# A change to a kernel

A Trainium2 kernel in Tile. Each change is traced through the code before it is run; then its result is given, and at the end why.

## The inputs

From the reference program:

~~~python
D_MODEL = 1024
BATCH = 1
SEQ = 1024
DEPTH = 1
N_META = 16
BLOCK = 128
META_PAD = BLOCK - N_META
RET_HEADS = 4
RET_DK = D_MODEL // 8
RET_DV = D_MODEL // 4
DIFF_HEADS = 8
DIFF_HD = D_MODEL // 16
DIFF_VD = 2 * DIFF_HD
CONV_WIDTH = D_MODEL
CONV_K = 3
N_BRANCH = 3
BRANCH_W = D_MODEL
D_FF = 4 * D_MODEL
EPS = 1e-6
NEG_INF = -1e30
IN_WIDTHS = (RET_HEADS * RET_DK, RET_HEADS * RET_DK, RET_HEADS * RET_DV, RET_HEADS * RET_DV,
             2 * DIFF_HEADS * DIFF_HD, 2 * DIFF_HEADS * DIFF_HD, DIFF_HEADS * DIFF_VD,
             CONV_WIDTH, CONV_WIDTH, CONV_WIDTH, N_BRANCH * D_MODEL)
D_IN = sum(IN_WIDTHS)
kernel_name = "hybrid_retention_diffattn_shortconv_block"
_drawn_inputs = setup_inputs
def setup_inputs(seed: int = 0) -> dict:
    key = jax.random.key(seed)
    ks = jax.random.split(key, 13)
    nrm = jax.random.normal
    f32 = jnp.float32
    return {
        "x": nrm(ks[0], (BATCH, SEQ, D_MODEL), f32),
        "meta_tokens": nrm(ks[1], (N_META, D_MODEL), f32),
        "norm1_w": 1.0 + 0.02 * nrm(ks[2], (DEPTH, D_MODEL), f32),
        "w_in": nrm(ks[3], (DEPTH, D_MODEL, D_IN), f32) * D_MODEL ** -0.5,
        "conv_w": nrm(ks[4], (DEPTH, CONV_K, CONV_WIDTH), f32) * CONV_K ** -0.5,
        "diff_lambda": 0.1 * nrm(ks[5], (DEPTH, 4, DIFF_HD), f32),
        "diff_subln_w": 1.0 + 0.02 * nrm(ks[6], (DEPTH, DIFF_VD), f32),
        "w_branch": nrm(ks[7], (DEPTH, N_BRANCH, BRANCH_W, D_MODEL), f32) * BRANCH_W ** -0.5,
        "w_out": nrm(ks[8], (DEPTH, D_MODEL, D_MODEL), f32) * D_MODEL ** -0.5,
        "norm2_w": 1.0 + 0.02 * nrm(ks[9], (DEPTH, D_MODEL), f32),
        "w_up": nrm(ks[10], (DEPTH, D_MODEL, D_FF), f32) * D_MODEL ** -0.5,
        "w_down": nrm(ks[11], (DEPTH, D_FF, D_MODEL), f32) * D_FF ** -0.5,
        "final_norm_w": 1.0 + 0.02 * nrm(ks[12], (D_MODEL,), f32),
    }
def setup_inputs(seed=0):
    import zlib
    import numpy as np
    out = dict(_drawn_inputs(seed))
    spreads = {}
    factors = {'diff_subln_w': 7.148, 'norm2_w': 3.545, 'final_norm_w': 2.875}
    for name, (base, spread) in spreads.items():
        noise = np.random.default_rng([zlib.crc32(name.encode()), seed]).standard_normal(out[name].shape)
        drawn = base * np.exp(spread * noise) if base else spread * noise
        out[name] = __import__('jax').numpy.asarray(drawn.astype(out[name].dtype))
    for name, factor in factors.items():
        out[name] = (out[name] * factor).astype(out[name].dtype)
    return out
~~~

## The kernel

This version passes the check below. Parts that the changes do not touch are left out, as marked.

~~~python
import math
from contextlib import ExitStack
import numpy as np
import concourse.bacc as bacc
import concourse.bass as bass
import concourse.tile as tile
from concourse import mybir
from concourse._compat import with_exitstack
from concourse.bass_utils import run_bass_kernel_spmd
F32 = mybir.dt.float32
F32R = mybir.dt.float32r
I32 = mybir.dt.int32
AF = mybir.ActivationFunctionType
ALU = mybir.AluOpType
P = 128
D = 1024
SEQ = 1024
META = 16
T = SEQ + META
KT = D // P
FF = 4 * D
EPS = 1e-6
NEG = -1e30
LAM_INIT = 0.8 - 0.6 * math.exp(-0.3 * 0)
RH = 4
DH = 8
G_RQ, G_RK, G_RV, G_RG = 0, 4, 8, 16
G_DQ, G_DK, G_DV = 24, 32, 40
G_CB, G_CC, G_CX, G_GATE = 48, 56, 64, 72
CH_ALL = ((0, 348), (348, 346), (694, 346))
CH_TOK = ((META, 512), (META + 512, 512))
CH_CONV = ((META - 2, 342), (META + 340, 342), (META + 682, 342))
V_N1, V_N2, V_FN, V_CONV, V_SUB = 0, 8, 16, 24, 48
# ... lines 34 to 39 stand in the diff
    for i in range(k):
        w = -(-(n - c) // (k - i))
        w += w % 2
        w = min(w, n - c)
        out.append((c, w))
        c += w
    return out
@with_exitstack
def trunk_kernel(ctx: ExitStack, tc, x, w_in, w_branch, w_out, w_up, w_down, vecs, lam_in, consts, y):
    nc = tc.nc
    PSUM = bass.MemoryType.PSUM
    cp = ctx.enter_context(tc.tile_pool(name="cp", bufs=1))
    wp = ctx.enter_context(tc.tile_pool(name="wp", bufs=3))
    sp = ctx.enter_context(tc.tile_pool(name="sp", bufs=1))
    sm = ctx.enter_context(tc.tile_pool(name="sm", bufs=6))
    ps = ctx.enter_context(tc.tile_pool(name="ps", bufs=1, space=PSUM))
    dp = ctx.enter_context(tc.tile_pool(name="dp", bufs=1, space=bass.MemoryType.DRAM))
    SLOTS = {"H": 16, "A": 6, "Q": 4, "B": 4, "S": 2, "C": 8, "t2": 7, "R": 1}
    PSB = {"mm": 3, "s": 2, "t": 2, "o": 1}
    uid = [0]
    def slot(tag, shape, dt=F32):
        uid[0] += 1
        return sp.tile(shape, dt, tag=tag, bufs=SLOTS[tag], name=f"{tag}{uid[0]}")
    def bank(tag):
        uid[0] += 1
        return ps.tile([P, 512], F32, tag=tag, bufs=PSB[tag], name=f"p{tag}{uid[0]}")
    def small(shape, tag, dt=F32, bufs=4):
        uid[0] += 1
        return sm.tile(shape, dt, tag=tag, bufs=bufs, name=f"{tag}{uid[0]}")
    def dram(shape):
        uid[0] += 1
        return dp.tile(shape, F32, tag=f"d{uid[0]}", name=f"d{uid[0]}")
    v = nc.vector
    a = nc.scalar
    def f32(ap):
# ... lines 75 to 87 stand in the diff
    def rt(col, h, n=P):
# ... lines 89 to 97 stand in the diff
        a.copy(out=hi, in_=src)
        (eng or v).tensor_tensor(out=lo, in0=src, in1=f32(hi), op=ALU.subtract)
    HW = D // 2
    def weights(src, tag=None):
        out = []
        with tc.high_priority():
            for z in range(2):
                uid[0] += 1
                raw = wp.tile([P, HW], F32, tag="raw", name=f"raw{uid[0]}")
                nc.sync.dma_start(out=raw, in_=src[:, z * HW:(z + 1) * HW])
                if tag is None:
                    hi = wp.tile([P, HW], F32R, tag="whi", name=f"whi{uid[0]}")
                    lo = wp.tile([P, HW], F32R, tag="wlo", name=f"wlo{uid[0]}")
                else:
                    both = slot(tag, [P, 2, HW], F32R)
                    hi, lo = both[:, 0], both[:, 1]
                split(raw, hi, lo, nc.gpsimd)
                out.append((hi, lo))
        return out
    def kstep(pt, wt, xs, i, c0, w, start, stop):
        hi, lo = wt[i // 4]
        s = slice((i % 4) * P, (i % 4 + 1) * P)
        xh, xl = xs[i]
        nc.tensor.matmul(pt, lhsT=hi[:, s], rhs=xh[:, c0:c0 + w], start=start, stop=False)
        nc.tensor.matmul(pt, lhsT=hi[:, s], rhs=xl[:, c0:c0 + w], start=False, stop=False)
        nc.tensor.matmul(pt, lhsT=lo[:, s], rhs=xh[:, c0:c0 + w], start=False, stop=stop)
    def gemm(wt, xs, c0, w, tag="mm"):
        pt = bank(tag)[:, 0:w]
        n = len(xs)
        for i in range(n):
            kstep(pt, wt, xs, i, c0, w, i == 0, i == n - 1)
        return pt
    def gemm2(wt, xs):
        pts = [bank("mm") for _ in range(2)]
        n = len(xs)
        for i in range(n):
            for j in range(2):
                kstep(pts[j], wt, xs, i, j * 512, 512, i == 0, i == n - 1)
        return pts
    def rstd_from(ssq, n, r, u):
        a.activation(out=r, in_=ssq, func=AF.Ln, scale=1.0 / n, bias=epst)
        a.activation(out=r, in_=r, func=AF.Exp, scale=-0.5)
        v.scalar_tensor_tensor(out=u, in0=ssq, scalar=n * EPS, in1=r, op0=ALU.add, op1=ALU.mult)
        v.scalar_tensor_tensor(out=u, in0=u, scalar=-0.5 / n, in1=r, op0=ALU.mult, op1=ALU.mult)
        v.scalar_tensor_tensor(out=r, in0=u, scalar=1.5, in1=r, op0=ALU.add, op1=ALU.mult)
        return r
    def split_scaled(src, scale, hi, lo):
        a.activation(out=hi, in_=src, func=AF.Copy, scale=scale)
        v.scalar_tensor_tensor(out=lo, in0=src, scalar=scale, in1=f32(hi), op0=ALU.mult, op1=ALU.subtract)
    xr = [slot("C", [P, T]) for _ in range(KT)]
# ... lines 148 to 151 left out
    H = [(slot("H", [P, T], F32R), slot("H", [P, T], F32R)) for _ in range(KT)]
    R = slot("R", [P, T])
    def first_groups(g0, g1):
# ... lines 155 to 157 left out
        wts = [weights(w_in[g0])]
        load_x(range(1, 3))
        wts.append(weights(w_in[g1]))
        load_x(range(3, KT))
        pts = [[bank("mm") for _ in range(3)], [bank("s"), bank("s"), bank("t")]]
        def step(j, i):
            for (c0, w), pt in zip(CH_ALL, pts[j]):
                kstep(pt[:, 0:w], wts[j], H, i, c0, w, i == 0, i == KT - 1)
        for k in range(KT):
            split_scaled(xr[k], vec[:, V_N1 + k:V_N1 + k + 1], H[k][0], H[k][1])
# ... lines 168 to 170 left out
            a.activation(out=xr[k], in_=xr[k], func=AF.Square)
            if 0 < k < KT - 1:
                v.tensor_tensor(out=xr[0], in0=xr[0], in1=xr[k], op=ALU.add)
        for (c0, w), tag in zip(CH_ALL, ("o", "t", "o")):
            c = slice(c0, c0 + w)
            ssq = bank(tag)[:, 0:w]
            v.tensor_tensor(out=xr[0][:, c], in0=xr[0][:, c], in1=xr[KT - 1][:, c], op=ALU.add)
            nc.tensor.matmul(ssq, lhsT=ones, rhs=xr[0][:, c], start=True, stop=True)
            rstd_from(ssq, D, R[:, c], slot("t2", [P, w]))
        for k in (KT - 2, KT - 1):
            step(1, k)
        return [[pt[:, 0:w] for (c0, w), pt in zip(CH_ALL, pp)] for pp in pts]
    def scaled(out, pt, c0, w):
        v.tensor_tensor(out=out, in0=pt, in1=R[:, c0:c0 + w], op=ALU.mult)
    def lambdas():
        lamt = slot("t2", [P, 320])
        nc.sync.dma_start(out=lamt[:, 0:256], in_=lam_in)
        lp = lamt[:, 256:320]
        ls = small([P, 4], "ls", bufs=1)
        for i in range(2):
            v.tensor_tensor(out=lp, in0=lamt[:, i * 128:i * 128 + 64], in1=lamt[:, i * 128 + 64:i * 128 + 128], op=ALU.mult)
            v.tensor_reduce(out=ls[:, i:i + 1], in_=lp, axis=mybir.AxisListType.X, op=ALU.add)
        a.activation(out=ls[:, 2:4], in_=ls[:, 0:2], func=AF.Exp)
        v.tensor_tensor(out=nlam, in0=ls[:, 3:4], in1=ls[:, 2:3], op=ALU.subtract)
        v.tensor_scalar(out=nlam, in0=nlam, scalar1=-LAM_INIT, scalar2=None, op0=ALU.add)
        v.tensor_scalar(out=wsub, in0=vec[:, V_SUB:V_SUB + 1], scalar1=1.0 - LAM_INIT, scalar2=None, op0=ALU.mult)
    dT = [dram([P, SEQ]) for _ in range(KT)]
    cT = [dram([P, SEQ]) for _ in range(KT)]
    rT = [dram([P, SEQ]) for _ in range(KT)]
    def meta_stack(dst, src, first, scale=None):
        n = src.shape[-1]
        order = (0, 32, 64)
        hi_rows = (0, 64) if first else (0, 32)
        lo_row = 32 if first else 64
        for r0 in hi_rows:
            if scale is None:
                a.copy(out=dst[r0:r0 + META, 0:n], in_=src)
            else:
                a.activation(out=dst[r0:r0 + META, 0:n], in_=src, func=AF.Copy, scale=scale)
        if scale is None:
            v.tensor_tensor(out=dst[lo_row:lo_row + META, 0:n], in0=src, in1=f32(dst[0:META, 0:n]), op=ALU.subtract)
# ... lines 212 to 218 stand in the diff
            nc.sync.dma_start(out=cst, in_=consts)
            lambdas()
        else:
            wt = weights(w_in[G_DK + h])
            kp = (gemm(wt, H, c0, w) for c0, w in CH_ALL)
        kh0 = slot("A", [P, T], F32R)
        kh1 = slot("A", [P, T], F32R)
        kl = slot("A", [P, T], F32R)
        for (c0, w), pt in zip(CH_ALL, kp):
            c = slice(c0, c0 + w)
            kt = slot("t2", [P, w])
            scaled(kt, pt, c0, w)
            a.copy(out=kh0[0:64, c], in_=kt[0:64])
# ... lines 232 to 242 stand in the diff
            qt = slot("t2", [P, w])
            v.scalar_tensor_tensor(out=qt, in0=pt, scalar=qs, in1=R[:, c0:c0 + w], op0=ALU.mult, op1=ALU.mult)
            a.copy(out=q0[0:64, c], in_=qt[0:64])
# ... lines 246 to 338 stand in the diff
        wt = weights(w_in[G_CC + f])
# ... lines 340 to 351 stand in the diff
        v.scalar_tensor_tensor(out=yt, in0=u[:, 1:SEQ + 1], scalar=cw[1], in1=yt, op0=ALU.mult, op1=ALU.add)
        v.scalar_tensor_tensor(out=yt, in0=u[:, 2:SEQ + 2], scalar=cw[2], in1=yt, op0=ALU.mult, op1=ALU.add)
        wt = weights(w_in[G_CB + f])
        for c0, w in CH_TOK:
            pt = gemm(wt, H, c0, w)
# ... lines 357 to 414 stand in the diff
            for c0, w in CH_TOK:
                pt = gemm(wt, H, c0, w)
                yc = yt[z][:, c0 - META:c0 - META + w]
                gt = slot("t2", [P, w])
                sg = slot("t2", [P, w])
                scaled(gt, pt, c0, w)
# ... lines 421 to 442 stand in the diff
                c = half * 4 + i
                nc.tensor.matmul(sps[:, i * P:(i + 1) * P], lhsT=k32[:, META + c * P:META + (c + 1) * P],
                                 rhs=q32[:, c * P:(c + 1) * P], start=True, stop=True)
            ptf = slot("t2", [P, 4, P])
# ... lines 447 to 506 stand in the diff
    for br, src in ((2, cT), (1, dT), (0, rT)):
        def gate(f):
            if f >= KT:
                return None
            wt = weights(w_in[G_GATE + br * KT + f])
            out = []
            for c0, w in CH_TOK:
                pt = gemm(wt, H, c0, w)
                gt = slot("t2", [P, 512])
                scaled(gt, pt, c0, w)
                sig = a.activation(out=gt, in_=gt, func=AF.Sigmoid)
                last_sig[0] = sig
                out.append(gt)
            return out
        O = []
        def operands(ks):
            for k in ks:
                oh = slot(otags[2 * k], [P, SEQ], F32R)
                ol = slot(otags[2 * k + 1], [P, SEQ], F32R)
                for j in range(2):
                    uid[0] += 1
                    c = slice(j * 512, (j + 1) * 512)
                    raw = wp.tile([P, HW], F32, tag="raw", name=f"or{uid[0]}")
                    nc.sync.dma_start(out=raw, in_=src[k][:, c])
                    split(raw, oh[:, c], ol[:, c])
                O.append((oh, ol))
        gq = [gate(0)]
        operands(range(0, 4))
        gq.append(gate(1))
        operands(range(4, 8))
        for f in range(KT):
            gts = gq[f]
            wt = weights(w_branch[br * KT + f])
            if M[f] is None:
                M[f] = slot("C", [P, SEQ])
            if f == KT - 1:
                pts = gemm2(wt, O)
            else:
                pts = [gemm(wt, O, i * 512, 512) for i in range(2)]
            for i, pt in enumerate(pts):
                mc = M[f][:, i * 512:(i + 1) * 512]
                if br == 2:
                    v.tensor_tensor(out=mc, in0=pt, in1=gts[i], op=ALU.mult)
                else:
                    v.tensor_tensor(out=gts[i], in0=pt, in1=gts[i], op=ALU.mult)
                    v.tensor_tensor(out=mc, in0=mc, in1=gts[i], op=ALU.add)
            gq.append(gate(f + 2))
# ... lines 554 to 556 left out
    for k in range(KT):
        mh = slot("H", [P, SEQ], F32R)
        ml = slot("H", [P, SEQ], F32R)
        split(M[k], mh, ml)
        MO.append((mh, ml))
    X2, H2 = [], []
    acc = [None, None]
    for f in range(KT):
        wt = weights(w_out[f])
        x2 = slot("C", [P, SEQ])
        h2 = (slot(otags[2 * f], [P, SEQ], F32R), slot(otags[2 * f + 1], [P, SEQ], F32R))
        for i in range(2):
            uid[0] += 1
            c = slice(i * 512, (i + 1) * 512)
            raw = wp.tile([P, HW], F32, tag="raw", name=f"xr{uid[0]}")
            nc.sync.dma_start(out=raw, in_=x[:, f, META + i * 512:META + i * 512 + 512])
            pt = gemm(wt, MO, i * 512, 512)
            v.tensor_tensor(out=x2[:, c], in0=pt, in1=raw, op=ALU.add)
# ... lines 575 to 577 left out
    def sum_squares(c0, w):
        acc = slot("t2", [P, w])
        for k in range(KT):
# ... lines 581 to 583 left out
            else:
                sq = slot("t2", [P, w])
                a.activation(out=sq, in_=xc, func=AF.Square)
                v.tensor_tensor(out=acc, in0=acc, in1=sq, op=ALU.add)
        ssq = bank("o")[:, 0:w]
        nc.tensor.matmul(ssq, lhsT=ones, rhs=acc, start=True, stop=True)
        return ssq
    R2 = slot("R", [P, SEQ])
    for i in range(2):
        ssq = sum_squares(i * 512, 512)
        rstd_from(ssq, D, R2[:, i * 512:(i + 1) * 512], slot("t2", [P, 512]))
    NG = FF // (4 * P)
    def mlp_up(g):
        us = []
        for j in range(4):
            wt = weights(w_up[4 * g + j])
# ... lines 600 to 611 left out
        pt = gemm([wt], us, c0, w)
        xc = X2[f][:, c0:c0 + w]
        v.tensor_tensor(out=xc, in0=pt, in1=xc, op=ALU.add)
    def last_down(wts, us, c0, w):
        acc, tail = None, []
        for f in range(KT):
            down_acc(wts[f // 2][f % 2], us, f, c0, w)
            xc = X2[f][:, c0:c0 + w]
            sq = slot("t2", [P, w])
# ... lines 621 to 629 left out
    def finish(c0, w, parts):
        ssq = bank("o")[:, 0:w]
# ... lines 632 to 635 left out
        for j in range(KT // n):
            ot = slot("B", [P, n, w])
            for k in range(n):
                eng = nc.gpsimd if (n * j + k) % 4 == 3 else v
                eng.tensor_tensor(out=ot[:, k], in0=X2[n * j + k][:, c0:c0 + w], in1=r, op=ALU.mult)
            nc.sync.dma_start(out=y[:, n * j:n * j + n, c0:c0 + w], in_=ot)
    us = mlp_up(0)
    for g in range(NG):
        nus = mlp_up(g + 1) if g + 1 < NG else None
        if g + 1 < NG:
            for fp in range(4):
                wt = weights(w_down[4 * g + fp])
                for z in range(2):
                    for i in range(2):
                        down_acc(wt[z], us, 2 * fp + z, i * 512, 512)
        else:
            wts = [weights(w_down[4 * g + fp], tag="H") for fp in range(4)]
            todo = []
            for c0, w in ((0, 512), (512, 256), (768, 256)):
                todo.append((c0, w, last_down(wts, us, c0, w)))
                if len(todo) > 1:
                    finish(*todo.pop(0))
            finish(*todo.pop(0))
        us = nus
def shape_consts():
    i = np.arange(P, dtype=np.float64)[:, None]
    j = np.arange(T, dtype=np.float64)[None, :]
    dist = META + 7 * P + i - j
    z = np.where(dist >= 0, -dist, NEG)
    ident = np.eye(P)
# ... lines 666 to 669 left out
    for h in range(RH):
        lg = math.log1p(-2.0 ** (-5.0 - h))
        cols[:, R_GK + h] = np.exp(-lg * (r + 1)) * sc
        cols[:, R_KD + h] = np.exp(lg * (P - 1 - r)) * sc
        cols[:META, R_KM + h] = np.exp(lg * (META - 1 - r[:META])) * sc
        cols[:, R_S + h] = np.exp(lg * (r + 1))
        cols[:, R_S2 + h] = np.exp(2 * lg * (r + 1))
    return np.concatenate([z, ident, mask, cols], axis=1).astype(np.float32)
# ... lines 678 to 680 left out
def kernel(x, meta_tokens, norm1_w, w_in, conv_w, diff_lambda, diff_subln_w, w_branch, w_out,
           norm2_w, w_up, w_down, final_norm_w):
    g = [np.asarray(t) for t in (x, meta_tokens, norm1_w, w_in, conv_w, diff_lambda, diff_subln_w, w_branch,
                                 w_out, norm2_w, w_up, w_down, final_norm_w)]
    x, meta_tokens, norm1_w, w_in, conv_w, diff_lambda, diff_subln_w, w_branch, w_out, norm2_w, w_up, w_down, final_norm_w = g
    xt = np.concatenate([meta_tokens, x[0]], axis=0).T
    col = lambda t: t.reshape(KT, P).T
# ... lines 688 to 691 left out
    arrays = {
        "xt": xt.reshape(KT, P, T).transpose(1, 0, 2),
        "w_in": tile_cols(w_in[0]),
        "w_branch": np.concatenate([tile_cols(w_branch[0, i]) for i in range(3)], axis=0),
        "w_out": tile_cols(w_out[0]),
        "w_up": tile_cols(w_up[0]),
        "w_down": wd,
        "vecs": vecs,
        "lam": np.broadcast_to(diff_lambda[0].reshape(1, 256), (P, 256)),
        "consts": shape_consts(),
    }
    arrays = {k: np.ascontiguousarray(t) for k, t in arrays.items()}
    nc = bacc.Bacc("TRN2", target_bir_lowering=False, num_devices=1)
    aps = [nc.dram_tensor(k, t.shape, F32, kind="ExternalInput").ap() for k, t in arrays.items()]
    out = nc.dram_tensor("y", (P, KT, SEQ), F32, kind="ExternalOutput").ap()
    with tile.TileContext(nc) as tc:
        trunk_kernel(tc, *aps, out)
    r = run_bass_kernel_spmd(nc, [arrays], core_ids=[0])
    yt = r.results[0]["y"]
    return np.ascontiguousarray(yt.transpose(1, 0, 2).reshape(D, SEQ).T).reshape(1, SEQ, D)
~~~

## The check

Each version is built for the chip and then run in the instruction-level simulator with its race detector on. The run must end, and the outputs must be finite and agree with the reference within bounds. A version can fail by a data race, a semaphore race, a deadlock, NaN or inf, wrong values, a read of memory that it has not written, or a refusal by the build. The simulator fills memory that was never written with NaN and refuses most reads of bytes that still belong to an earlier tile. Tile gives a tile its slot at its first write; tiles of one tag take their slots in the order in which the code first writes them, while other ready work may be reordered; a deadlock over slots is found when the kernel is built.

## Change 1, to the kernel above

~~~diff
--- before.py
+++ after.py
@@ -34,6 +34,8 @@
 R_GK, R_KD, R_KM, R_S, R_S2 = 0, 4, 8, 12, 16
 C_Z, C_ID, C_MASK, C_RT = 0, T, T + P, T + 2 * P
 C_W = T + 2 * P + 20
+ATT_WAITS = (0, 1, 1, 1, 1, 2, 2, 2, 1, 1, 2, 2)
+RET_WAITS = (2, 1, 2, 1, 2, 1, 2, 1, 2)
 def split_cols(n):
     k = max(1, -(-n // 512))
     out, c = [], 0
@@ -75,13 +77,12 @@
         return ap.bitcast(F32)
     cst = cp.tile([P, C_W], F32, name="cst")
     vec = cp.tile([P, 49], F32, name="vec")
-    ones = cp.tile([P, P], F32, name="ones")
-    zero = cp.tile([P, P], F32, name="zero")
+    onesr = cp.tile([P, P], F32R, name="onesr")
     epst = cp.tile([P, 1], F32, name="epst")
     wsub = cp.tile([P, 1], F32, name="wsub")
     nlam = cp.tile([P, 1], F32, name="nlam")
     ma = [cp.tile([96, 256], F32R, name=f"ma{i}") for i in range(1)]
-    vm = [cp.tile([96, P], F32R, name=f"vm{i}") for i in range(1)]
+    vm = [cp.tile([96, P], F32R, name=f"vm{i}") for i in range(2)]
     ident = cst[:, C_ID:C_ID + P]
     mask = cst[:, C_MASK:C_MASK + P]
     zb = cst[:, C_Z:C_Z + T]
@@ -89,9 +90,9 @@
         return cst[0:n, C_RT + col + h:C_RT + col + h + 1]
     with tc.high_priority():
         a.preload_act_table_set("natural_log_exp_and_others")
+    v.memset(epst, EPS)
+    ones = f32(onesr)
     v.memset(ones, 1.0)
-    v.memset(epst, EPS)
-    v.memset(zero, 0.0)
     for t in ma + vm:
         v.memset(f32(t), 0.0)
     def split(src, hi, lo, eng=None):
@@ -212,7 +213,14 @@
         else:
             v.scalar_tensor_tensor(out=dst[lo_row:lo_row + META, 0:n], in0=src, scalar=scale,
                                    in1=f32(dst[0:META, 0:n]), op0=ALU.mult, op1=ALU.subtract)
-    def diff_dense(h):
+    def transpose_pairs(src, ncol, each):
+        for half in range(2):
+            tp = bank("t")
+            for i in range(4):
+                c0 = META + (half * 4 + i) * P
+                nc.tensor.transpose(tp[:, i * P:(i + 1) * P], src[:, c0:c0 + P], ident)
+            each(half, tp)
+    def diff_dense(h, out):
         qs = 0.125 * 2.0 ** (h + 1)
         if h == 0:
             kp, vp = first_groups(G_DK, G_DV)
@@ -232,11 +240,22 @@
             a.copy(out=kh1[64:128, c], in_=kt[64:128])
             v.tensor_tensor(out=kl[0:64, c], in0=kt[0:64], in1=f32(kh0[0:64, c]), op=ALU.subtract)
             v.tensor_tensor(out=kl[64:128, c], in0=kt[64:128], in1=f32(kh1[64:128, c]), op=ALU.subtract)
-        nc.sync.dma_start(out=f32(kh0[64:128, :]), in_=f32(kh0[0:64, :]))
-        nc.sync.dma_start(out=f32(kh1[0:64, :]), in_=f32(kh1[64:128, :]))
+            if c0 + w == T:
+                nc.sync.dma_start(out=f32(kh0[64:128, :]), in_=f32(kh0[0:64, :]))
+                nc.sync.dma_start(out=f32(kh1[0:64, :]), in_=f32(kh1[64:128, :]))
+            yield
+        if h > 0:
+            wt = weights(w_in[G_DV + h])
+            vp = (gemm(wt, H, c0, w) for c0, w in CH_ALL)
+        vf = slot("B", [P, T])
+        for (c0, w), pt in zip(CH_ALL, vp):
+            scaled(vf[:, c0:c0 + w], pt, c0, w)
+            yield
         wt = weights(w_in[G_DQ + h])
         q0 = slot("Q", [P, SEQ], F32R)
         q1 = slot("Q", [P, SEQ], F32R)
+        vh = slot("C", [P, SEQ], F32R)
+        vl = slot("C", [P, SEQ], F32R)
         for c0, w in CH_TOK:
             pt = gemm(wt, H, c0, w)
             c = slice(c0 - META, c0 - META + w)
@@ -246,93 +265,102 @@
             a.copy(out=q1[64:128, c], in_=qt[64:128])
             v.tensor_tensor(out=q0[64:128, c], in0=qt[0:64], in1=f32(q0[0:64, c]), op=ALU.subtract)
             v.tensor_tensor(out=q1[0:64, c], in0=qt[64:128], in1=f32(q1[64:128, c]), op=ALU.subtract)
-        if h > 0:
-            wt = weights(w_in[G_DV + h])
-            vp = (gemm(wt, H, c0, w) for c0, w in CH_ALL)
-        vf = slot("B", [P, T])
-        for (c0, w), pt in zip(CH_ALL, vp):
-            scaled(vf[:, c0:c0 + w], pt, c0, w)
-        vh = slot("C", [P, SEQ], F32R)
-        vl = slot("C", [P, SEQ], F32R)
-        tp = bank("t")
-        nc.tensor.transpose(tp[0:META, 0:P], vf[:, 0:META], ident)
-        meta_stack(vm[0], tp[0:META, 0:P], False)
-        for half in range(2):
-            tp = bank("t")
-            for i in range(4):
-                c0 = META + (half * 4 + i) * P
-                nc.tensor.transpose(tp[:, i * P:(i + 1) * P], vf[:, c0:c0 + P], ident)
-            split(tp, vh[:, half * 512:half * 512 + 512], vl[:, half * 512:half * 512 + 512])
-        return (q0, q1), (kh0, kh1), kl, vh, vl
+            if c0 == META:
+                tp = bank("t")
+                nc.tensor.transpose(tp[0:META, 0:P], vf[:, 0:META], ident)
+                meta_stack(vm[h % 2], tp[0:META, 0:P], False)
+                transpose_pairs(vf, P, lambda i, tp: split(tp, vh[:, i * 512:i * 512 + 512], vl[:, i * 512:i * 512 + 512]))
+            yield
+        out.append(((q0, q1), (kh0, kh1), kl, vh, vl))
     def diff_attn(h, ops):
         q, kh, kl, vh, vl = ops
         slope = 2.0 ** -(h + 1)
         o32 = slot("C", [P, SEQ])
-        for g in range(4):
-            att = []
-            for b in (2 * g + 1, 2 * g + 2):
-                n = META + P * b
-                qc = slice((b - 1) * P, b * P)
-                off = (8 - b) * P
-                st = small([P, 2], "st")
-                pr = []
-                for m in range(2):
-                    pt = slot("B" if m == 0 else "S", [P, n])
-                    pr.append(pt)
-                    rows = slice(64 * m, 64 * m + 64)
-                    mx = None
-                    for c0, w in split_cols(n):
-                        sps = bank("s")
-                        cw = max(w, 256)
-                        c = slice(c0, c0 + cw)
-                        nc.tensor.matmul(sps[:, 0:cw], lhsT=q[m][:, qc], rhs=kh[m][:, c], start=True, stop=False)
-                        nc.tensor.matmul(sps[:, 0:cw], lhsT=q[m][rows, qc], rhs=kl[rows, c], start=False, stop=True)
-                        mn = small([P, 1], "mx", bufs=8)
-                        v.tensor_tensor_reduce(out=pt[:, c0:c0 + w], in0=sps[:, 0:w], in1=zb[:, off + c0:off + c0 + w],
-                                               scale=1.0, scalar=(-3.0e38 if mx is None else mx),
-                                               op0=ALU.add, op1=ALU.max, accum_out=mn)
-                        mx = mn
-                    nb = small([P, 1], "nb")
-                    v.tensor_scalar(out=nb, in0=mx, scalar1=-slope, scalar2=None, op0=ALU.mult)
-                    a.activation(out=pt, in_=pt, func=AF.Exp, scale=slope, bias=nb, accum_out=st[:, m:m + 1])
-                rs = small([P, 2], "rs")
-                v.reciprocal(out=rs, in_=st)
-                v.tensor_scalar(out=pr[1], in0=pr[1], scalar1=rs[:, 1:2], scalar2=nlam, op0=ALU.mult, op1=ALU.mult)
-                v.scalar_tensor_tensor(out=pr[0], in0=pr[0], scalar=rs[:, 0:1], in1=pr[1], op0=ALU.mult, op1=ALU.add)
-                att.append(pr[0])
+        def logits(b, m, st):
+            n = META + P * b
+            qc = slice((b - 1) * P, b * P)
+            off = (8 - b) * P
+            pt = slot("B" if m == 0 else "S", [P, n])
+            rows = slice(64 * m, 64 * m + 64)
+            mx = None
+            for c0, w in split_cols(n):
+                sps = bank("s")
+                cw = max(w, 256)
+                c = slice(c0, c0 + cw)
+                nc.tensor.matmul(sps[:, 0:cw], lhsT=q[m][:, qc], rhs=kh[m][:, c], start=True, stop=False)
+                nc.tensor.matmul(sps[:, 0:cw], lhsT=q[m][rows, qc], rhs=kl[rows, c], start=False, stop=True)
+                mn = small([P, 1], "mx", bufs=8)
+                v.tensor_tensor_reduce(out=pt[:, c0:c0 + w], in0=sps[:, 0:w], in1=zb[:, off + c0:off + c0 + w],
+                                       scale=1.0, scalar=(-3.0e38 if mx is None else mx),
+                                       op0=ALU.add, op1=ALU.max, accum_out=mn)
+                mx = mn
+            nb = small([P, 1], "nb")
+            v.tensor_scalar(out=nb, in0=mx, scalar1=-slope, scalar2=None, op0=ALU.mult)
+            a.activation(out=pt, in_=pt, func=AF.Exp, scale=slope, bias=nb, accum_out=st[:, m:m + 1])
+            return pt
+        def combine(p0, p1, st):
+            rs = small([P, 2], "rs")
+            v.reciprocal(out=rs, in_=st)
+            v.tensor_scalar(out=p1, in0=p1, scalar1=rs[:, 1:2], scalar2=nlam, op0=ALU.mult, op1=ALU.mult)
+            v.scalar_tensor_tensor(out=p0, in0=p0, scalar=rs[:, 0:1], in1=p1, op0=ALU.mult, op1=ALU.add)
+        def values(g, att):
             op = bank("o")[:, 0:256]
             tp = bank("t")
             for i in range(2):
                 nc.tensor.transpose(tp[0:META, i * P:(i + 1) * P], att[i][:, 0:META], ident)
             meta_stack(ma[0], tp[0:META, 0:256], True)
-            nc.tensor.matmul(op, lhsT=vm[0], rhs=ma[0], start=True, stop=False)
+            nc.tensor.matmul(op, lhsT=vm[h % 2], rhs=ma[0], start=True, stop=False)
             for p in range(g + 1):
                 tp = bank("t")
-                for tt in range(2):
-                    t = 2 * p + tt
-                    for i in range(2):
-                        masked = p == g and tt == 1 and i == 0
-                        src = zero if masked else att[i][:, META + t * P:META + (t + 1) * P]
-                        nc.tensor.transpose(tp[:, tt * 256 + i * P:tt * 256 + (i + 1) * P], src, ident)
                 ah = slot("t2", [P, 512], F32R)
                 al = slot("t2", [P, 512], F32R)
-                split(tp, ah, al)
+                z = P if p == g else 0
+                if z:
+                    nc.gpsimd.memset(f32(ah[:, 0:P]), 0.0)
+                    nc.gpsimd.memset(f32(al[:, 0:P]), 0.0)
+                for tt in range(2):
+                    for i in range(2):
+                        if z and tt == 1 and i == 0:
+                            continue
+                        c0 = META + (2 * p + tt) * P
+                        d0 = (1 - tt) * 256 + i * P
+                        nc.tensor.transpose(tp[:, d0:d0 + P], att[i][:, c0:c0 + P], ident)
+                split(tp[:, z:512], ah[:, z:512], al[:, z:512])
                 for tt in range(2):
                     t = slice((2 * p + tt) * P, (2 * p + tt + 1) * P)
-                    c = slice(tt * 256, tt * 256 + 256)
+                    c = slice((1 - tt) * 256, (1 - tt) * 256 + 256)
                     last = p == g and tt == 1
                     nc.tensor.matmul(op, lhsT=vh[:, t], rhs=ah[:, c], start=False, stop=False)
                     nc.tensor.matmul(op, lhsT=vh[:, t], rhs=al[:, c], start=False, stop=False)
                     nc.tensor.matmul(op, lhsT=vl[:, t], rhs=ah[:, c], start=False, stop=last)
             a.copy(out=o32[:, g * 256:(g + 1) * 256], in_=op)
-            if g % 2 == 1:
-                c = slice((g - 1) * 256, (g + 1) * 256)
-                sq = slot("t2", [P, 512])
-                a.activation(out=sq, in_=o32[:, c], func=AF.Square)
-                ssq = bank("t")
-                nc.tensor.matmul(ssq, lhsT=ones, rhs=sq, start=True, stop=True)
-                r = rstd_from(ssq, P, slot("t2", [P, 512]), sq)
-                v.scalar_tensor_tensor(out=o32[:, c], in0=o32[:, c], scalar=wsub, in1=r, op0=ALU.mult, op1=ALU.mult)
+        def subnorm(g):
+            oc = o32[:, g * 256:(g + 1) * 256]
+            wk = slot("t2", [P, 2, 256])
+            sq = slot("t2", [P, 2, 256], F32R)
+            a.activation(out=wk[:, 0], in_=oc, func=AF.Square)
+            split(wk[:, 0], sq[:, 0], sq[:, 1])
+            ssq = bank("t")[:, 0:256]
+            nc.tensor.matmul(ssq, lhsT=onesr, rhs=sq[:, 0], start=True, stop=False)
+            nc.tensor.matmul(ssq, lhsT=onesr, rhs=sq[:, 1], start=False, stop=True)
+            r = rstd_from(ssq, P, wk[:, 0], wk[:, 1])
+            v.scalar_tensor_tensor(out=oc, in0=oc, scalar=wsub, in1=r, op0=ALU.mult, op1=ALU.mult)
+        waits = ATT_WAITS
+        att = []
+        for b in range(1, 9):
+            st = small([P, 2], "st")
+            p0 = logits(b, 0, st)
+            p1 = logits(b, 1, st)
+            combine(p0, p1, st)
+            att.append(p0)
+            yield waits[b - 1]
+            if b % 2 == 0:
+                g = b // 2 - 1
+                values(g, att[-2:])
+                if g > 0:
+                    subnorm(g - 1)
+                yield waits[8 + g]
+        subnorm(3)
         nc.gpsimd.dma_start(out=dT[h], in_=o32)
     def conv(f):
         u = slot("C", [P, SEQ + 2])
@@ -340,12 +368,14 @@
         for c0, w in CH_CONV:
             pt = gemm(wt, H, c0, w)
             scaled(u[:, c0 - 14:c0 - 14 + w], pt, c0, w)
+            yield
         wt = weights(w_in[G_CX + f])
         for c0, w in CH_CONV:
             pt = gemm(wt, H, c0, w)
             uc = u[:, c0 - 14:c0 - 14 + w]
             v.tensor_tensor(out=uc, in0=pt, in1=uc, op=ALU.mult)
             nc.gpsimd.tensor_tensor(out=uc, in0=uc, in1=R[:, c0:c0 + w], op=ALU.mult)
+            yield
         yt = slot("C", [P, SEQ])
         cw = [vec[:, V_CONV + 3 * f + i:V_CONV + 3 * f + i + 1] for i in range(3)]
         v.tensor_scalar(out=yt, in0=u[:, 0:SEQ], scalar1=cw[0], scalar2=None, op0=ALU.mult)
@@ -357,58 +387,59 @@
             yc = yt[:, c0 - META:c0 - META + w]
             v.tensor_tensor(out=yc, in0=pt, in1=yc, op=ALU.mult)
             nc.gpsimd.tensor_tensor(out=yc, in0=yc, in1=R[:, c0:c0 + w], op=ALU.mult)
-        nc.gpsimd.dma_start(out=cT[f], in_=yt)
-    for h in range(DH):
-        ops = diff_dense(h)
-        diff_attn(h, ops)
-        conv(h)
-    def ret_dense(h):
+            if c0 != META:
+                nc.gpsimd.dma_start(out=cT[f], in_=yt)
+            yield
+    def ret_dense(h, out):
         wt = weights(w_in[G_RK + h])
         k32 = slot("A", [P, T])
         for c0, w in CH_ALL:
             pt = gemm(wt, H, c0, w)
             scaled(k32[:, c0:c0 + w], pt, c0, w)
-        kth = slot("Q", [P, SEQ], F32R)
-        ktl = slot("Q", [P, SEQ], F32R)
-        tp = bank("t")
-        nc.tensor.transpose(tp[0:META, 0:P], k32[:, 0:META], ident)
-        meta_stack(vm[0], tp[0:META, 0:P], False, scale=rt(R_KM, h, META))
-        for half in range(2):
-            tp = bank("t")
-            for i in range(4):
-                c0 = META + (half * 4 + i) * P
-                nc.tensor.transpose(tp[:, i * P:(i + 1) * P], k32[:, c0:c0 + P], ident)
-            c = slice(half * 512, half * 512 + 512)
-            a.activation(out=kth[:, c], in_=tp, func=AF.Copy, scale=rt(R_KD, h))
-            v.scalar_tensor_tensor(out=ktl[:, c], in0=tp, scalar=rt(R_KD, h), in1=f32(kth[:, c]),
-                                   op0=ALU.mult, op1=ALU.subtract)
+            yield
         wt = weights(w_in[G_RQ + h])
         q32 = slot("A", [P, SEQ])
         qh = slot("Q", [P, SEQ], F32R)
         ql = slot("Q", [P, SEQ], F32R)
+        kth = slot("Q", [P, SEQ], F32R)
+        ktl = slot("Q", [P, SEQ], F32R)
+        def put_k(i, tp):
+            c = slice(i * 512, i * 512 + 512)
+            a.activation(out=kth[:, c], in_=tp, func=AF.Copy, scale=rt(R_KD, h))
+            v.scalar_tensor_tensor(out=ktl[:, c], in0=tp, scalar=rt(R_KD, h), in1=f32(kth[:, c]),
+                                   op0=ALU.mult, op1=ALU.subtract)
         for c0, w in CH_TOK:
             pt = gemm(wt, H, c0, w)
             c = slice(c0 - META, c0 - META + w)
             scaled(q32[:, c], pt, c0, w)
             split(q32[:, c], qh[:, c], ql[:, c])
+            if c0 == META:
+                tp = bank("t")
+                nc.tensor.transpose(tp[0:META, 0:P], k32[:, 0:META], ident)
+                meta_stack(vm[h % 2], tp[0:META, 0:P], False, scale=rt(R_KM, h, META))
+                transpose_pairs(k32, P, put_k)
+            yield
         vt = [[slot("C", [P, 4, 256], F32R) for _ in range(2)] for _ in range(2)]
+        def turn(z, vf):
+            tp = bank("t")
+            nc.tensor.transpose(tp[0:META, 0:P], vf[:, 0:META], ident)
+            meta_stack(ma[0][:, z * P:(z + 1) * P], tp[0:META, 0:P], True)
+            def put_v(i, tp):
+                split(tp.rearrange("p (c v) -> p c v", v=P), vt[i][0][:, :, z * P:(z + 1) * P], vt[i][1][:, :, z * P:(z + 1) * P])
+            transpose_pairs(vf, P, put_v)
+        prev = None
         for z in range(2):
             wt = weights(w_in[G_RV + 2 * h + z])
             vf = slot("B", [P, T])
             for c0, w in CH_ALL:
                 pt = gemm(wt, H, c0, w)
                 scaled(vf[:, c0:c0 + w], pt, c0, w)
-            tp = bank("t")
-            nc.tensor.transpose(tp[0:META, 0:P], vf[:, 0:META], ident)
-            meta_stack(ma[0][:, z * P:(z + 1) * P], tp[0:META, 0:P], True)
-            for half in range(2):
-                tp = bank("t")
-                for i in range(4):
-                    c0 = META + (half * 4 + i) * P
-                    nc.tensor.transpose(tp[:, i * P:(i + 1) * P], vf[:, c0:c0 + P], ident)
-                tpv = tp.rearrange("p (c v) -> p c v", v=P)
-                split(tpv, vt[half][0][:, :, z * P:(z + 1) * P], vt[half][1][:, :, z * P:(z + 1) * P])
-        return q32, qh, ql, k32, kth, ktl, vt
+                if prev is not None and c0 == 0:
+                    turn(0, prev)
+                yield
+            prev = vf
+        out.append((q32, qh, ql, k32, kth, ktl, vt))
+        late.append(lambda: turn(1, prev))
     def ret_gate(h, yt):
         for z in range(2):
             wt = weights(w_in[G_RG + 2 * h + z])
@@ -421,22 +452,17 @@
                 a.activation(out=sg, in_=gt, func=AF.Sigmoid)
                 v.tensor_tensor(out=yc, in0=yc, in1=gt, op=ALU.mult)
                 v.tensor_tensor(out=yc, in0=yc, in1=sg, op=ALU.mult)
-            nc.gpsimd.dma_start(out=rT[2 * h + z], in_=yt[z])
+                if c0 != META:
+                    nc.gpsimd.dma_start(out=rT[2 * h + z], in_=yt[z])
+                yield
     def mm3(out, l, r, start, stop):
         nc.tensor.matmul(out, lhsT=l[0], rhs=r[0], start=start, stop=False)
         nc.tensor.matmul(out, lhsT=l[0], rhs=r[1], start=False, stop=False)
         nc.tensor.matmul(out, lhsT=l[1], rhs=r[0], start=False, stop=stop)
-    def ret_core(h, ops):
+    def ret_core(h, ops, yt):
         q32, qh, ql, k32, kth, ktl, vt = ops
-        gam = 1.0 - 2.0 ** (-5.0 - h)
         sdec = math.exp(P * math.log1p(-2.0 ** (-5.0 - h)))
-        up = bank("s")[:, 0:256]
-        nc.tensor.matmul(up, lhsT=vm[0], rhs=ma[0], start=True, stop=True)
-        st = slot("t2", [P, 256])
-        a.copy(out=st, in_=up)
-        sh = slot("S", [P, 2, 256], F32R)
-        split(st, sh[:, 0], sh[:, 1])
-        yt = [slot("A", [P, SEQ]) for _ in range(2)]
+        pts = []
         for half in range(2):
             sps = bank("s")
             for i in range(4):
@@ -447,60 +473,106 @@
             v.scalar_tensor_tensor(out=ptf, in0=sps.rearrange("p (c i) -> p c i", i=P), scalar=rt(R_GK, h),
                                    in1=mask.unsqueeze(1).broadcast_to([P, 4, P]), op0=ALU.mult, op1=ALU.mult)
             ptr = slot("B", [P, 2, 4, P], F32R)
-            pth, ptl = ptr[:, 0], ptr[:, 1]
-            split(ptf, pth, ptl)
-            for i in range(4):
-                c = half * 4 + i
-                cs = slice(c * P, (c + 1) * P)
-                vc = (vt[half][0][:, i], vt[half][1][:, i])
-                if c % 2 == 0:
-                    yp = bank("o")
-                yo = yp[:, (c % 2) * 256:(c % 2) * 256 + 256]
-                mm3(yo, (pth[:, i], ptl[:, i]), vc, True, False)
-                mm3(yo, (qh[:, cs], ql[:, cs]), (sh[:, 0], sh[:, 1]), False, True)
-                if c < 7:
-                    up = bank("s")[:, 0:256]
-                    mm3(up, (kth[:, cs], ktl[:, cs]), vc, True, True)
-                    nst = slot("t2", [P, 256])
-                    v.scalar_tensor_tensor(out=nst, in0=st, scalar=sdec, in1=up, op0=ALU.mult, op1=ALU.add)
-                    sh = slot("S", [P, 2, 256], F32R)
-                    split(nst, sh[:, 0], sh[:, 1])
-                    st = nst
-                if c % 2 == 1:
-                    bs = small([P, 2, 6], "bs")
-                    mv = small([P, 2, 2], "mv")
-                    ysb = slot("t2", [P, 2, 256])
-                    ypv = yp.rearrange("p (c v) -> p c v", v=256)
-                    a.copy(out=ysb, in_=ypv)
-                    for j in range(2):
-                        v.bn_stats(out=bs[:, j], in_=ysb[:, j])
-                        v.bn_aggr(out=mv[:, j], in_=bs[:, j])
-                    av = small([P, 2, 1], "av")
-                    v.tensor_scalar(out=av, in0=mv[:, :, 1:2], scalar1=rt(R_S2, h), scalar2=EPS, op0=ALU.mult, op1=ALU.add)
-                    it = small([P, 2, 1], "it", dt=I32)
-                    v.tensor_scalar(out=it, in0=av.bitcast(I32), scalar1=1, scalar2=None, op0=ALU.logical_shift_right)
-                    v.tensor_scalar(out=it, in0=it, scalar1=-1, scalar2=0x5f3759df, op0=ALU.mult, op1=ALU.add)
-                    rr = it.bitcast(F32)
-                    tt = small([P, 2, 1], "tt")
-                    for _ in range(4):
-                        v.tensor_tensor(out=tt, in0=rr, in1=rr, op=ALU.mult)
-                        v.scalar_tensor_tensor(out=tt, in0=tt, scalar=-0.5, in1=av, op0=ALU.mult, op1=ALU.mult)
-                        v.scalar_tensor_tensor(out=rr, in0=tt, scalar=1.5, in1=rr, op0=ALU.add, op1=ALU.mult)
-                    v.tensor_scalar(out=rr, in0=rr, scalar1=rt(R_S, h), scalar2=None, op0=ALU.mult)
-                    for j in range(2):
-                        v.tensor_scalar(out=ysb[:, j], in0=ysb[:, j], scalar1=mv[:, j, 0:1], scalar2=rr[:, j],
-                                        op0=ALU.subtract, op1=ALU.mult)
-                    tp = bank("t")
-                    for z in range(2):
-                        for j in range(2):
-                            nc.tensor.transpose(tp[:, (2 * z + j) * P:(2 * z + j + 1) * P], ysb[:, j, z * P:(z + 1) * P], ident)
-                    for z in range(2):
-                        a.copy(out=yt[z][:, (c - 1) * P:(c + 1) * P], in_=tp[:, z * 256:z * 256 + 256])
-        return yt
+            split(ptf, ptr[:, 0], ptr[:, 1])
+            pts.append(ptr)
+        yield RET_WAITS[0]
+        up = bank("s")[:, 0:256]
+        nc.tensor.matmul(up, lhsT=vm[h % 2], rhs=ma[0], start=True, stop=True)
+        st = slot("t2", [P, 256])
+        a.copy(out=st, in_=up)
+        sh = slot("S", [P, 2, 256], F32R)
+        split(st, sh[:, 0], sh[:, 1])
+        yt += [slot("A", [P, SEQ]) for _ in range(2)]
+        def turn(c, ysb):
+            tp = bank("t")
+            for z in range(2):
+                for j in range(2):
+                    nc.tensor.transpose(tp[:, (2 * z + j) * P:(2 * z + j + 1) * P], ysb[:, j, z * P:(z + 1) * P], ident)
+            for z in range(2):
+                a.copy(out=yt[z][:, c * P:(c + 2) * P], in_=tp[:, z * 256:z * 256 + 256])
+        pend = []
+        for c in range(8):
+            half, i = c // 4, c % 4
+            cs = slice(c * P, (c + 1) * P)
+            vc = (vt[half][0][:, i], vt[half][1][:, i])
+            if c % 2 == 0:
+                yp = bank("o")
+            yo = yp[:, (c % 2) * 256:(c % 2) * 256 + 256]
+            if c < 7:
+                up = bank("s")[:, 0:256]
+                mm3(up, (kth[:, cs], ktl[:, cs]), vc, True, True)
+                nst = slot("t2", [P, 256])
+                v.scalar_tensor_tensor(out=nst, in0=st, scalar=sdec, in1=up, op0=ALU.mult, op1=ALU.add)
+                nsh = slot("S", [P, 2, 256], F32R)
+                split(nst, nsh[:, 0], nsh[:, 1])
+            mm3(yo, (pts[half][:, 0, i], pts[half][:, 1, i]), vc, True, False)
+            mm3(yo, (qh[:, cs], ql[:, cs]), (sh[:, 0], sh[:, 1]), False, True)
+            if c < 7:
+                st, sh = nst, nsh
+            if c % 2 == 1:
+                bs = small([P, 2, 6], "bs")
+                mv = small([P, 2, 2], "mv")
+                ysb = slot("t2", [P, 2, 256])
+                a.copy(out=ysb, in_=yp.rearrange("p (c v) -> p c v", v=256))
+                for j in range(2):
+                    v.bn_stats(out=bs[:, j], in_=ysb[:, j])
+                    v.bn_aggr(out=mv[:, j], in_=bs[:, j])
+                av = small([P, 2, 1], "av")
+                v.tensor_scalar(out=av, in0=mv[:, :, 1:2], scalar1=rt(R_S2, h), scalar2=EPS, op0=ALU.mult, op1=ALU.add)
+                it = small([P, 2, 1], "it", dt=I32)
+                v.tensor_scalar(out=it, in0=av.bitcast(I32), scalar1=1, scalar2=None, op0=ALU.logical_shift_right)
+                v.tensor_scalar(out=it, in0=it, scalar1=-1, scalar2=0x5f3759df, op0=ALU.mult, op1=ALU.add)
+                rr = it.bitcast(F32)
+                tt = small([P, 2, 1], "tt")
+                for _ in range(4):
+                    v.tensor_tensor(out=tt, in0=rr, in1=rr, op=ALU.mult)
+                    v.scalar_tensor_tensor(out=tt, in0=tt, scalar=-0.5, in1=av, op0=ALU.mult, op1=ALU.mult)
+                    v.scalar_tensor_tensor(out=rr, in0=tt, scalar=1.5, in1=rr, op0=ALU.add, op1=ALU.mult)
+                v.tensor_scalar(out=rr, in0=rr, scalar1=rt(R_S, h), scalar2=None, op0=ALU.mult)
+                for j in range(2):
+                    v.tensor_scalar(out=ysb[:, j], in0=ysb[:, j], scalar1=mv[:, j, 0:1], scalar2=rr[:, j],
+                                    op0=ALU.subtract, op1=ALU.mult)
+                pend.append((c - 1, ysb))
+            yield RET_WAITS[1 + c]
+            if c % 2 == 0 and pend:
+                turn(*pend.pop(0))
+        turn(*pend.pop(0))
+    def chain(*gens):
+        for g in gens:
+            yield from g
+    def weave(core, fill):
+        for n in core:
+            for _ in range(n):
+                next(fill, None)
+        for _ in fill:
+            pass
+    def call_late():
+        while late:
+            late.pop(0)()
+        return
+        yield
+    late = []
+    box = []
+    for _ in diff_dense(0, box):
+        pass
+    for h in range(DH):
+        ops = box.pop(0)
+        nxt = diff_dense(h + 1, box) if h + 1 < DH else ret_dense(0, box)
+        weave(diff_attn(h, ops), chain(nxt, conv(h)))
+    prev = None
     for h in range(RH):
-        ops = ret_dense(h)
-        yt = ret_core(h, ops)
-        ret_gate(h, yt)
+        call = list(call_late())
+        ops = box.pop(0)
+        yt = []
+        fill = []
+        if prev is not None:
+            fill.append(ret_gate(h - 1, prev))
+        if h + 1 < RH:
+            fill.append(ret_dense(h + 1, box))
+        weave(ret_core(h, ops, yt), chain(*fill))
+        prev = yt
+    for _ in ret_gate(RH - 1, prev):
+        pass
     last_sig = [None]
     M = [None] * KT
     otags = ["Q"] * 4 + ["B"] * 4 + ["S"] * 2 + ["A"] * 6
~~~

### Trace

1. The diff, hunk by hunk.
 - Constants: adds `ATT_WAITS` (12 entries) and `RET_WAITS` (9).
 - `cp` pool: `ones` and `zero` leave, `onesr` (F32R) arrives, and `vm` grows from 1 to 2 buffers. `ma` stays at 1.
 - Memsets: `ones` becomes a F32 view of `onesr`.
 - `transpose_pairs`: two "t" banks per call, one callback per half.
 - `diff_dense`: becomes a generator. V moves before Q, and `vm[h % 2]` is used.
 - `diff_attn`: split into `logits`, `combine`, `values` and `subnorm`, with yields. The zero transposes become `gpsimd.memset` of `ah`/`al`, and the sum of squares becomes a hi/lo F32R matmul.
 - `conv`, `ret_dense`, `ret_gate`: generators. `ret_dense` allocates `qh, ql, kth, ktl` (tag "Q", 4 slots) and defers `turn`.
 - `ret_core`: score tiles first, `turn` delayed, yields.
 - Driver: `weave` interleaves head h with the next head's dense work. `SLOTS` and `PSB` are unchanged.

2. Constants and memsets. Bytes per partition: two 512-byte tiles leave, and `onesr` plus the second `vm` add 2 × 512, so the growth is 0. `v.memset(ones, 1.0)` writes the bytes of `onesr` before either matmul reads them. In the printed lines `zero` has no remaining reader; some lines are left out. Closed on what is printed.

3. `values`, masked block. With `z = P`, the skipped case is tt = 1, i = 0, whose destination is `d0 = 0`, columns 0:128. Those columns of `ah`/`al` are cleared by `nc.gpsimd.memset`, which touches SBUF only. The split reads `tp[:, z:512]`, all of it transposed. The matmul for tt takes columns `(1 - tt) * 256`, matching `d0`. Closed by `split(tp[:, z:512], ah[:, z:512], al[:, z:512])`.

4. `subnorm`. The hi and lo parts of the squares accumulate in one "t" bank, with start on the first matmul and stop on the second. `ones` is exact in the reduced format. `subnorm(g - 1)` runs after `values(g - 1)` has written `o32`, and `subnorm(3)` runs last. Closed.

5. `diff_dense(h + 1)` under `diff_attn(h)`, h < 7.
 - A: 3 + 3 = 6 of 6.
 - Q: 2 + 2 = 4 of 4.
 - C: `vh, vl` of two heads, `o32`, `u` and `yt` make 7 of 8.
 - B: two live `p0` plus one `vf` make 3 of 4.
 - `vm[h % 2]` separates the two heads.
 The "t" banks taken by `transpose_pairs` are emptied into `vh`/`vl`, whose C slots are free. No wait here points at later code. Closed.

6. The transition h = 7, where the fill is `chain(ret_dense(0, box), conv(7))`. Running totals of `next` calls in `weave`:
 - b1 gives 0, b2 gives 1.
 - `values(0)`, then 2.
 - b3 gives 3, b4 gives 4.
 - `values(1)`, then 5.
 - b5 gives 6, b6 gives 8.
 - `values(2)`, then 10.
 - b7 gives 12, b8 gives 14.
 - `values(3)`, then 16.
 `ret_dense(0)` stops as follows: calls 1-3 are K, 4-5 are Q, 6-8 are V for z = 0, and 9-11 are V for z = 1. Call 4 therefore sits between `logits` of b4 and `values(1)`.

7. What call 4 does. `split(q32[:, c], qh[:, c], ql[:, c])` first writes `qh, ql`. These take the two Q slots freed by head 6, while `q0, q1` of head 7 hold the other two. Next, `nc.tensor.transpose(tp[0:META, 0:P], k32[:, 0:META], ident)` uses one "t" bank, emptied into `vm[0]`. `transpose_pairs(k32, P, put_k)` then fills two "t" banks, and each is read by `a.activation(out=kth[:, c], in_=tp, ...)` and by the write of `ktl`. These are the first writes of `kth` and `ktl`.
 Question: is there a Q slot for `kth`? The live tiles are `q0(7), q1(7), qh(0), ql(0)`, which is 4 of 4. `qh, ql` are last read in `ret_core(0)`. `q0(7)` is read by `nc.tensor.matmul(sps[:, 0:cw], lhsT=q[m][:, qc], ...)` for every b up to 8. So `kth` waits at least for `logits(8, 0, st)`.

8. Could `logits(8, ...)` run ahead while `kth` waits? Other ready work may be reordered, so only its own needs count. It writes `pt = slot("B" ...)`, and first writes of tag B follow code order: b4, b5 (before call 6), `vf` of z = 0 (call 6), b6, `vf` of z = 1 (call 9), b7, b8. B has 4 slots. `p0` of b1 and b2 go free after `values(0)`. `p0` of b3 and b4 are held until `values(1)` transposes them. With b5 and `vf` the four slots are full. `vf` of z = 0 is released only by `turn(0, prev)` at call 9, and b5 only by `values(2)`. The first write of b6's `p0` therefore needs `values(1)`, and b8 stands behind b6.

9. Can `values(1)` proceed? Its first act on "t" is `tp = bank("t")`, filled by a transpose of `att[i][:, 0:META]`. Tag "t" has 2 banks, first written in code order. The two k32 halves precede it and both stay unread until `kth`/`ktl` have slots. Half 0's bank is not released, because its only reader is `put_k(0, tp)`. Half 1 either holds the other bank or is still to be written ahead of `values(1)` in the same order. Could the earlier meta tile leave a bank free? It does, but half 1, which precedes `values(1)`, takes it. The cycle is:
 - `values(1)` waits for a "t" bank, released by `put_k`.
 - `put_k` waits for a Q slot, released by head 7's b8 logits.
 - The b8 logits wait behind b6 for a B slot, released by `values(1)` (`vf` and b5 also stand behind it).
 Every edge is a slot need fixed by code order, so no reordering of ready work breaks it. The fault holds on every schedule.

10. A second place: `ma[0]`. `turn(0, prev)` at call 9 writes `ma[0][:, 0:128]` for retention head 0. `values(3)`, after call 14, then runs `meta_stack(ma[0], tp[0:META, 0:256], True)` and overwrites those columns with head 7's attention weights. The late `turn(1, ...)` restores only columns 128:256. `ret_core(0)` then reads `nc.tensor.matmul(up, lhsT=vm[h % 2], rhs=ma[0], ...)` with wrong columns 0:128. That would give finite wrong values, but only in a kernel that gets built.

11. The retention phase, by the same slot test. In `ret_core(0)`, `ret_dense(1)` reaches its Q writes while head 0 still holds all four Q slots. Its `put_k` tiles again hold the "t" banks, so the delayed `turn` calls wait. The chunks c = 2 to 7 need only "s", "o" and "t2". At most three `ysb` and a few state tiles are held of 7 "t2" slots before `qh` and `kth` of head 0 are finished, so this stall resolves. B holds 2 `ptr` plus 2 `vf`, 4 of 4, and `call_late` frees the last `vf` before the next `ptr`. C holds 4 + 4 `vt`. No cycle there.

12. Weighing. Step 9 is certain and is met when slots are assigned, while the kernel is built. Step 10 is also certain but would show only in the outputs of a run. The new operands traced are legal, and the byte total is unchanged. The forecast is a deadlock over slots at the hand-over from differential head 7 to retention head 0, through tags "t", "Q" and "B".

Verdict before the run: it deadlocks (chance of passing: 4 in 100).

### Result

The version deadlocked.

~~~text
DeadlockException: Deadlock detected!
Tile Q1556_8061 (needed by I-8101, InstActivation from kernel.py::408) is waiting for a slot of tag 'Q' of pool 'sp' (bufs=4); all of that tag's slots are held by Q1402_7243, Q1403_7244, Q1554_8059, Q1555_8060.
Tile pt1563_8111 (needed by I-8112, InstMatmult from kernel.py::310) is waiting for a slot of tag 't' of pool 'ps' (bufs=2); all of that tag's slots are held by pt1560_8096, pt1561_8103.
Tile ps1604_8284 (needed by I-8285, InstMatmult from kernel.py::290) is waiting for a slot of tag 's' of pool 'ps' (bufs=2); all of that tag's slots are held by ps1598_8270, ps1600_8275.
Tile B1597_8269 (needed by I-8274, InstCustomDveAnt from kernel.py::293) is waiting for a slot of tag 'B' of pool 'sp' (bufs=4); all of that tag's slots are held by B1527_7965, B1538_8014, B1575_8193, B1594_8241.
Tile pmm1652_8578 (needed by I-8579, InstMatmult from kernel.py::122) is waiting for a slot of tag 'mm' of pool 'ps' (bufs=3); all of that tag's slots are held by pmm1629_8435, pmm1633_8480, pmm1648_8539.
Tile whi1691_8791 (needed by I-8793, InstTensorCopy from kernel.py::99) is waiting for a slot of tag 'whi' of pool 'wp' (bufs=3); all of that tag's slots are held by whi1650_8568, whi1651_8574, whi1690_8785.
Tile raw1712_9001 (needed by I-9002, InstDMACopy from kernel.py::108) is waiting for a slot of tag 'raw' of pool 'wp' (bufs=3); all of that tag's slots are held by raw1691_8789, raw1699_8895, raw1700_8901.
If the tiles on a line above must be live at the same time, raise bufs= for their tag or give some of them another tag.
  line 779, in kernel: with tile.TileContext(nc) as tc:
~~~

## Trying a fix

Step 9 found it: Q1556 is `kth`, shut out by head 7's Q1402 and Q1403; pt1560 and pt1561 are the unread k32 halves; pt1563 is `values(1)`, and B1597 is b6. With `conv(7)` filling first, `put_k` follows `values(2)`, and step 10's overwrite goes too.

~~~diff
--- before.py
+++ after.py
@@ -559,5 +559,5 @@
         ops = box.pop(0)
         nxt = diff_dense(h + 1, box) if h + 1 < DH else ret_dense(0, box)
-        weave(diff_attn(h, ops), chain(nxt, conv(h)))
+        weave(diff_attn(h, ops), chain(nxt, conv(h)) if h + 1 < DH else chain(conv(h), nxt))
     prev = None
     for h in range(RH):
~~~

`conv(7)` takes calls 1 to 8, so `put_k` comes in call 12, after b7. `logits(8)` then needs no "t" bank, and its B slot is freed by `values(2)`; it releases `q0` and `q1` for `kth` and `ktl`. `turn(0, prev)` moves to call 17, after `values(3)` has read `ma[0]`. The risk is a hidden stall in the retention phase, where `kth` again waits for Q; at most six of seven "t2" slots are counted there. Chance of passing: 86 in 100.

The patched version passed the check.

The run confirms that the build now orders every slot and that the values agree; the patched version was not run on a chip. The patch cures the fault for the check. The weave still places 16 calls inside `diff_attn(7)`; calls 17 to 19, written after it, are now V for z = 1 instead of the end of `conv(7)`. "its B slot is freed by `values(2)`" is wrong: b5 to b8 fill four slots, so `values(1)` suffices. The `ma[0]` gain was not tested alone.

## Why change 1 failed

The deciding rule is from the message and the slot rule: a tag's slots go out in code order of first writes, so once every bank of a tag holds a tile with a reader that waits for a slot, every later tile of that tag waits too. The first kernel also emptied its `k32` transposes into `kth` and `ktl`, but it ran `ret_dense` only after `diff_attn(7)` in the code, when no attention write stood behind them.

On a chip. The build stops while the instructions are being ordered, so no program exists and nothing reaches a chip.

The trace in hindsight. Step 9 decided it; steps 6 to 8 supply its counts.

One step is false. Step 11 says "The chunks c = 2 to 7 need only "s", "o" and "t2"". For c < 7 they also take `nsh = slot("S", [P, 2, 256], F32R)`, and odd c takes `small` tiles. Its verdict, that no cycle arises in the retention phase, held: the patched version left that code unchanged and passed.

Step 10's second fault is real in the code of change 1, though that version never ran. Step 2's word on `zero` was limited, as it says, to the printed lines.

To carry over. When a change interleaves the next stage's code with a running stage, check each slot the inserted code fills, in PSUM or SBUF: whether any of its readers writes a tile whose slot is held by the running stage, whether such tiles can take all the slots of their tag, and whether the running stage needs that tag before it can release the slot it holds.
